# A change to a kernel

A Trainium2 kernel in Tile for eight cores. Each change is traced through the code before it is run; then its result is given, and at the end why.

## The inputs

From the reference program:

~~~python
D_MODEL = 1024
BATCH = 1
SEQ = 1024
DEPTH = 1
ML_WIDTH = D_MODEL // 2
ML_HEADS = 4
ML_HEAD_DIM = ML_WIDTH // ML_HEADS
ML_CHUNK = 128
G_WIDTH = D_MODEL // 4
G_HEADS = 4
G_HEAD_DIM = G_WIDTH // G_HEADS
G_CHUNK = 128
C_WIDTH = D_MODEL // 4
C_GROUPS = 4
CONV_WIDTH = 31
MIX_WIDTH = ML_WIDTH + G_WIDTH + C_WIDTH
P_IN = 4 * ML_WIDTH + 2 * ML_HEADS + 2 * G_WIDTH + 2 * C_WIDTH
N_EXPERTS = 16
N_GROUPS = 4
EXPERTS_PER_GROUP = N_EXPERTS // N_GROUPS
TOP_K = 2
D_EXPERT = D_MODEL // 2
DEEPNORM_ALPHA = (2.0 * DEPTH) ** 0.25
DEEPNORM_BETA = (8.0 * DEPTH) ** -0.25
LN_EPS = 1e-5
kernel_name = "hybrid_mlstm_gmlp_conv_groupmoe_deepnorm"
~~~

The reference program's inputs, by name, type and shape, before any split over the cores:

~~~text
x: bfloat16 [1, 1024, 1024]
w_in: bfloat16 [1, 1024, 3080]
b_in: bfloat16 [1, 3080]
mlstm_norm_w: bfloat16 [1, 512]
gmlp_norm_w: bfloat16 [1, 256]
gmlp_norm_b: bfloat16 [1, 256]
gmlp_ws: bfloat16 [1, 4, 128, 128]
gmlp_bs: bfloat16 [1, 4, 128]
conv_w: bfloat16 [1, 31, 256]
conv_b: bfloat16 [1, 256]
conv_norm_w: bfloat16 [1, 256]
conv_norm_b: bfloat16 [1, 256]
w_out: bfloat16 [1, 1024, 1024]
ln1_w: bfloat16 [1, 1024]
ln1_b: bfloat16 [1, 1024]
router_w: bfloat16 [1024, 16]
router_b: bfloat16 [16]
w_gate: bfloat16 [1, 16, 1024, 512]
w_up: bfloat16 [1, 16, 1024, 512]
w_down: bfloat16 [1, 16, 512, 1024]
ln2_w: bfloat16 [1, 1024]
ln2_b: bfloat16 [1, 1024]
~~~

## The kernel

This version passes the check below. Parts that the changes do not touch are left out, as marked.

~~~python
from concourse import bass, mybir
BF = mybir.dt.bfloat16
F32 = mybir.dt.float32
U32 = mybir.dt.uint32
I32 = mybir.dt.int32
ALU = mybir.AluOpType
ACTF = mybir.ActivationFunctionType
AX = mybir.AxisListType
ALPHA = 2.0 ** 0.25
GROUPS = [list(range(8))]
BIG = 1.0e30
def input_shard_spec():
    half = (None, None, None, "hbm")
    return {"w_gate": half, "w_up": half, "w_down": (None, None, "hbm", None)}
def bc(ap, shape):
    return ap.to_broadcast(shape)
def kernel(tc, ins, outs):
    build(tc, ins, outs, None)
def build(tc, ins, outs, stage):
# ... lines 20 to 23 left out
    pid_sp = nc.sync.partition_id()
    from contextlib import ExitStack
    ctx = ExitStack()
    with ctx:
        cst = ctx.enter_context(tc.sbuf_pool(name="cst", bufs=1))
        wk = ctx.enter_context(tc.sbuf_pool(name="wk", bufs=1))
        ps = ctx.enter_context(tc.psum_pool(name="ps", bufs=8))
        def psum(shape, dt=F32, name="ps"):
            return ps.tile(shape, dt, name=name, tag="ps")
        x = ins["x"][0]
# ... lines 34 to 91 stand in the diff
        gp.memset(idf[:], 0.0)
        gp.affine_select(out=idf[:], in_=idf[:], compare_op=ALU.not_equal, fill=1.0, base=0,
                         pattern=[[-1, 128]], channel_multiplier=1)
        nc.vector.tensor_copy(idb[:], idf[:])
        onesf = cst.tile([128, 128], F32, name="onesf")
        gp.memset(onesf[:], 1.0)
        triu = cst.tile([128, 128], F32, name="triu")
        gp.affine_select(out=triu[:], in_=onesf[:], compare_op=ALU.is_ge, fill=0.0, base=0,
                         pattern=[[1, 128]], channel_multiplier=-1)
        ntriu = cst.tile([128, 128], F32, name="ntriu")
        nc.vector.tensor_scalar_mul(ntriu[:], triu[:], -1.0)
        bigm = cst.tile([128, 128], F32, name="bigm")
        nc.vector.tensor_scalar(bigm[:], triu[:], -BIG, BIG, ALU.mult, ALU.add)
        onesb = cst.tile([1, 512], BF, name="onesb")
        nc.vector.memset(onesb[:], 1.0)
        one1 = cst.tile([1, 1], F32, name="one1")
        nc.vector.memset(one1[:], 1.0)
        cmk = cst.tile([128, 8, 8], F32, name="cmk")
        gp.memset(cmk[:], 1.0)
        gp.affine_select(out=cmk[:], in_=cmk[:], compare_op=ALU.is_ge, fill=0.0, base=-1,
                         pattern=[[1, 8], [-1, 8]], channel_multiplier=0)
        maskr = cst.tile([128, 1, 8], F32, name="maskr")
        nc.vector.tensor_copy(maskr[:], cmk[:, bass.ds(pid_v, 1), :])
        rst = cst.tile([128, 32], F32, name="rst")
        nc.vector.memset(rst[:], 1.0)
        nc.vector.memset(rst[:].rearrange("p (h r) -> p h r", r=8)[:, :, 0:1], 0.0)
        nhalf = cst.tile([128, 4], F32, name="nhalf")
        nc.vector.memset(nhalf[:], -0.5)
        iota16 = cst.tile([128, 16], F32, name="iota16")
        gp.iota(iota16[:], pattern=[[1, 16]], base=0, channel_multiplier=0,
                allow_small_or_imprecise_dtypes=True)
        def iota(shape, pattern, mult, base=0, dt=F32, name="io"):
            t = cst.tile(shape, dt, name=name)
            gp.iota(t[:], pattern=pattern, base=base, channel_multiplier=mult, allow_small_or_imprecise_dtypes=True)
            return t
        io128 = iota([128, 128], [[1, 128]], 0, dt=BF, name="io128")
        io8 = iota([128, 8], [[1, 8]], 0, name="io8")
        kio = iota([128, 11], [[1, 11]], 0, name="kio")
        sval = iota([128, 8], [[128, 8]], 1, name="sval")
        thr = iota([128, 11, 3], [[128, 11], [-128, 3]], 0, name="thr")
        thx = cst.tile([128, 11, 3], F32, name="thx")
# ... lines 133 to 138 stand in the diff
            t = wk.tile([128, n], F32, name=name)
            gp.tensor_scalar(t[:], var_ap, eps, None, ALU.add)
            gp.tensor_tensor(t[:], t[:], nhalf[:, 0:n], ALU.pow)
            return t
        xT = wk.tile([128, 8, 160], BF, name="xT")
        for hf in range(2):
            pt = psum([128, 4, 160], BF)
            for j in range(4):
                k = hf * 4 + j
                nc.tensor.transpose(pt[:, j, 32:160], xo[:, k * 128:(k + 1) * 128], idb[:])
                nc.tensor.transpose(pt[:, j, 0:32], xh[:, k * 128:(k + 1) * 128], idb[0:32, 0:32])
            (nc.vector.tensor_copy if hf == 0 else nc.scalar.copy)(xT[:, hf * 4:hf * 4 + 4, :], pt[:])
        cwT = cst.tile([128, 2, 31], F32, name="cwT")
        wsT = cst.tile([128, 4, 128], BF, name="wsT")
        bsT = cst.tile([128, 4], F32, name="bsT")
        pt = psum([128, 2, 32], BF)
        for g in range(2):
            nc.tensor.transpose(pt[:, g, 0:31], cw_r[:, g * 128:(g + 1) * 128], idb[0:31, 0:31])
        nc.scalar.mul(cwT[:], pt[:, :, 0:31], 0.5)
        pt = psum([128, 512], BF)
        for h in range(4):
            nc.tensor.transpose(pt[:, h * 128:(h + 1) * 128], ws_r[:, h, :], idb[:])
        nc.vector.tensor_tensor(wsT[:], pt[:].rearrange("p (h t) -> p h t", h=4),
                                bc(triu[:].unsqueeze(1), [128, 4, 128]), ALU.mult)
        pt = psum([128, 4], BF)
        nc.tensor.transpose(pt[:, 0:4], bs_r[:], idb[0:4, 0:4])
# ... lines 165 to 172 stand in the diff
            for k in range(8):
# ... lines 174 to 181 stand in the diff
        nc.vector.scalar_tensor_tensor(nab[:], ifs[:, 4:8], -1.0, ifs[:, 4:8], ALU.mult, ALU.min)
        ex = wk.tile([128, 4], F32, name="ex")
        nc.scalar.activation(ex[:], nab[:], ACTF.Exp)
        ln = wk.tile([128, 4], F32, name="ln")
        nc.scalar.activation(ln[:], ex[:], ACTF.Ln, bias=1.0)
        lf = wk.tile([128, 4], F32, name="lf")
        nc.vector.scalar_tensor_tensor(lf[:], ifs[:, 4:8], 0.0, ln[:], ALU.min, ALU.subtract)
        pR = psum([128, 4, 128])
        for h in range(4):
            nc.tensor.matmul(pR[:, h, :], lhsT=bc(lf[:, h:h + 1], [128, 128]), rhs=ntriu[:], start=True, stop=False)
            nc.tensor.matmul(pR[:, h, :], lhsT=bc(ifs[:, h:h + 1], [128, 128]), rhs=idf[:], start=False, stop=True)
        pb = psum([128, 8])
# ... lines 194 to 197 left out
        R = wk.tile([128, 4, 128], F32, name="R", tag="RR")
        nc.scalar.copy(R[:], pR[:])
# ... lines 200 to 202 left out
        for h in range(4):
            nc.vector.tensor_tensor_scan(cm[:, h, :], R[:, h, :], R[:, h, :], -3.0e38, ALU.max, ALU.max)
        wls = wk.tile([128, 4], F32, name="wls")
        nc.vector.tensor_sub(wls[:], rcol[:], cm[:, :, 127])
        wl = wk.tile([128, 4], F32, name="wl")
        nc.scalar.activation(wl[:], wls[:], ACTF.Exp)
        mT = wk.tile([128, 4, 128], F32, name="mT", tag="MT")
        nc.vector.tensor_tensor(mT[:], cm[:], bc(bigm[:].unsqueeze(1), [128, 4, 128]), ALU.add)
        ET = wk.tile([128, 4, 128], F32, name="ET", tag="ET")
        for h in range(4):
            nc.scalar.activation(ET[:, h, :], mT[:, h, :], ACTF.Exp, bias=rcol[:, h:h + 1], scale=-1.0)
        prm = psum([128, 4])
        for h in range(4):
            nc.tensor.matmul(prm[:, h:h + 1], lhsT=cm[0:1, h, :], rhs=one1[:], start=True, stop=True)
        rmax = wk.tile([128, 4], F32, name="rmax")
        nc.vector.tensor_copy(rmax[:], prm[:])
        p_k = proj_tok(wk_, 0, 512, 512)
# ... lines 220 to 247 stand in the diff
            nc.tensor.transpose(pt[:, h, :], ksb[:, h * 128:(h + 1) * 128], idb[:])
        nc.vector.tensor_copy(kT[:], pt[:])
        p_q = psum([128, 4, 128])
        for h in range(4):
            nc.tensor.matmul(p_q[:, h, :], lhsT=brow[:, h * 128:(h + 1) * 128], rhs=onesb[:, 0:128],
                             start=True, stop=False)
            for k in range(8):
                nc.tensor.matmul(p_q[:, h, :], lhsT=wq_[:, k, h * 128:(h + 1) * 128], rhs=xT[:, k, 32:160],
                                 start=False, stop=(k == 7))
        qT = wk.tile([128, 4, 128], BF, name="qT")
        nc.scalar.copy(qT[:], p_q[:])
        pS = psum([128, 4, 128])
        for h in range(4):
# ... lines 261 to 273 stand in the diff
        nc.vector.bn_stats(bst[:], ug[:, 256:512])
        mv = wk.tile([128, 2], F32, name="mv")
        nc.vector.bn_aggr(mv[:], bst[:])
        rsg = rstd_of(mv[:, 1:2], 1e-5, 1, "rsg")
        z1 = wk.tile([128, 256], F32, name="z1", tag="RR")
        nc.vector.tensor_scalar(z1[:], ug[:, 256:512], mv[:, 0:1], rsg[:], ALU.subtract, ALU.mult)
        gp.tensor_tensor(z1[:], z1[:], gnw[:], ALU.mult)
        zb = wk.tile([128, 256], BF, name="zb")
        gp.tensor_tensor(zb[:], z1[:], gnb[:], ALU.add)
        pz = psum([128, 4, 64])
# ... lines 284 to 286 left out
        for h in range(4):
            nc.vector.scalar_tensor_tensor(hc[:, 512 + h * 64:512 + (h + 1) * 64], pz[:, h, :], bsT[:, h:h + 1],
                                           ug[:, h * 64:(h + 1) * 64], ALU.add, ALU.mult)
        cT = wk.tile([128, 2, 160], BF, name="cT")
        for g in range(2):
            pa = psum([128, 160])
            pbb = psum([128, 160])
            for (p, off) in ((pa, 0), (pbb, 256)):
                c0 = off + g * 128
                nc.tensor.matmul(p[:], lhsT=brow[:, 2568 + c0:2568 + c0 + 128], rhs=onesb[:, 0:160],
                                 start=True, stop=False)
                for k in range(8):
                    nc.tensor.matmul(p[:], lhsT=wc_[:, k, c0:c0 + 128], rhs=xT[:, k, :],
# ... lines 300 to 302 left out
            nc.vector.scalar_tensor_tensor(cT[:, g, :], th[:], 1.0, pa[:], ALU.add, ALU.mult)
            nc.vector.tensor_scalar(cT[:, g, 0:32], cT[:, g, 0:32], maskr[:, 0, 0:1], None, ALU.mult)
        pcv = psum([128, 256])
        for g in range(2):
            nc.tensor.matmul(pcv[:, g * 128:(g + 1) * 128], lhsT=onesb[:, 0:128],
                             rhs=cb_row[:, g * 128:(g + 1) * 128], start=True, stop=False)
            for j in range(31):
                nc.tensor.matmul(pcv[:, g * 128:(g + 1) * 128], lhsT=cT[:, g, 2 + j:130 + j],
                                 rhs=diag[:, g, j, :], start=False, stop=(j == 30))
        bst2 = wk.tile([128, 6], F32, name="bst2")
        nc.vector.bn_stats(bst2[:], pcv[:])
# ... lines 314 to 316 left out
        c1 = wk.tile([128, 256], F32, name="c1", tag="MT")
        nc.vector.tensor_scalar(c1[:], pcv[:], mv2[:, 0:1], rsc[:], ALU.subtract, ALU.mult)
        gp.tensor_tensor(c1[:], c1[:], cnw[:], ALU.mult)
        gp.tensor_tensor(c1[:], c1[:], cnb[:], ALU.add)
        c2 = wk.tile([128, 256], F32, name="c2", tag="ET")
        nc.scalar.activation(c2[:], c1[:], ACTF.Tanh, scale=0.5)
        nc.vector.tensor_scalar(c2[:], c2[:], 0.5, 0.5, ALU.mult, ALU.add)
        nc.vector.tensor_tensor(hc[:, 768:1024], c2[:], c1[:], ALU.mult)
        p_o = proj_tok(wo_, 0, 512, 1536)
        og = wk.tile([128, 512], F32, name="og")
# ... lines 327 to 333 stand in the diff
        nc.vector.tensor_tensor(gm[:], ag[:, :, 4:8].rearrange("p r h -> p h r"), mrb, ALU.mult)
        gsc = wk.tile([128, 32], F32, name="gsc")
        nc.vector.tensor_tensor_scan(gsc[:], rst[:], gm[:].rearrange("p h r -> p (h r)"), 0.0, ALU.mult, ALU.add)
        gsc3 = gsc[:].rearrange("p (h r) -> p h r", r=8)
        tot = gsc3[:, :, 7]
        nc.vector.tensor_tensor(am[:], ag[:, :, 0:4].rearrange("p r h -> p h r"), gsc3, ALU.subtract)
        nc.vector.tensor_tensor(am[:], am[:], bc(gsc3[:, :, 7:8], [128, 4, 8]), ALU.add)
        nc.vector.tensor_tensor(am[:], am[:], mrb, ALU.mult)
        pen = wk.tile([128, 1, 8], F32, name="pen")
        nc.vector.tensor_scalar(pen[:], maskr[:], BIG, -BIG, ALU.mult, ALU.add)
        nc.vector.tensor_tensor(am[:], am[:], bc(pen[:], [128, 4, 8]), ALU.add)
        M = wk.tile([128, 4], F32, name="M")
        nc.vector.reduce_max(M[:], am[:], axis=AX.X)
        nc.vector.tensor_tensor(M[:], M[:], tot, ALU.max)
        nc.vector.tensor_tensor(am[:], am[:], bc(M[:].unsqueeze(2), [128, 4, 8]), ALU.subtract)
        wt = wk.tile([128, 4, 8], F32, name="wt")
        nc.scalar.activation(wt[:], am[:], ACTF.Exp)
        mm = wk.tile([128, 4], F32, name="mm")
        nc.vector.tensor_tensor(mm[:], rmax[:], M[:], ALU.max)
        f12 = wk.tile([128, 3, 4], F32, name="f12")
        nc.vector.tensor_sub(f12[:, 0, :], rmax[:], mm[:])
# ... lines 355 to 370 stand in the diff
                    nc.tensor.matmul(pn[:, j, :], lhsT=qT[:, h, :], rhs=sst[:, r, h, :], start=(r == 0), stop=(r == 7))
            for j in range(2):
                h = hf * 2 + j
                nc.vector.scalar_tensor_tensor(num[:, h, :], pn[:, j, :], f12[:, 1, h:h + 1], nloc[:, h, :],
                                               ALU.mult, ALU.add)
        den = wk.tile([128, 4], F32, name="den")
        nc.vector.scalar_tensor_tensor(den[:], num[:, :, 128], -1.0, num[:, :, 128], ALU.mult, ALU.max)
        nc.vector.tensor_tensor(den[:], den[:], f12[:, 2, :], ALU.max)
        rden = wk.tile([128, 4], F32, name="rden")
        nc.vector.reciprocal(rden[:], den[:])
        bs4 = wk.tile([128, 4, 6], F32, name="bs4")
        mv4 = wk.tile([128, 4, 2], F32, name="mv4")
        for h in range(4):
            nc.vector.bn_stats(bs4[:, h, :], num[:, h, 0:128])
# ... lines 385 to 391 left out
        for h in range(4):
            nc.vector.tensor_scalar(ha[:, h, :], num[:, h, 0:128], mv4[:, h, 0:1], rs4[:, h:h + 1],
                                    ALU.subtract, ALU.mult)
        nc.vector.tensor_tensor(hc[:, 0:512], ha[:].rearrange("p h d -> p (h d)"), og[:], ALU.mult)
        hT = wk.tile([128, 8, 128], BF, name="hT", tag="XH")
        for hf in (1, 0):
            pt = psum([128, 4, 128], BF)
            for j in range(4):
                k = hf * 4 + j
                nc.tensor.transpose(pt[:, j, :], hc[:, k * 128:(k + 1) * 128], idb[:])
            (nc.vector.tensor_copy if hf == 0 else nc.scalar.copy)(hT[:, hf * 4:hf * 4 + 4, :], pt[:])
        x1 = wk.tile([128, 1024], F32, name="x1", tag="RT0")
        st1 = wk.tile([128, 2, 6], F32, name="st1")
        for n in range(2):
            py = psum([128, 512])
            for i, k in enumerate((4, 5, 6, 7, 0, 1, 2, 3)):
                nc.tensor.matmul(py[:], lhsT=hT[:, k, :], rhs=w_out[:, k, n * 512:(n + 1) * 512],
                                 start=(i == 0), stop=(i == 7))
            nc.vector.scalar_tensor_tensor(x1[:, n * 512:(n + 1) * 512], xo[:, n * 512:(n + 1) * 512], ALPHA, py[:],
                                           ALU.mult, ALU.add)
            nc.vector.bn_stats(st1[:, n, :], x1[:, n * 512:(n + 1) * 512])
        mv1 = wk.tile([128, 2], F32, name="mv1")
# ... lines 414 to 423 stand in the diff
        x1T = wk.tile([128, 8, 128], BF, name="x1T", tag="XH")
        for hf in range(2):
            pt = psum([128, 4, 128], BF)
            for j in range(4):
                k = hf * 4 + j
                nc.tensor.transpose(pt[:, j, :], x1b[:, k * 128:(k + 1) * 128], idb[:])
            (nc.vector.tensor_copy if hf == 0 else nc.scalar.copy)(x1T[:, hf * 4:hf * 4 + 4, :], pt[:])
        xall = tc.dram_tile([8, 128, 1024], BF, name="xall")
# ... lines 432 to 437 stand in the diff
            nc.tensor.matmul(pl[:], lhsT=x1T[:, k, :], rhs=rw[:, k, :], start=(k == 0), stop=(k == 7))
        sg = wk.tile([128, 16], F32, name="sg")
        nc.scalar.activation(sg[:], pl[:], ACTF.Exp, scale=-1.0)
        nc.vector.tensor_scalar(sg[:], sg[:], 1.0, None, ALU.add)
        nc.vector.reciprocal(sg[:], sg[:])
        sel = wk.tile([128, 4, 4], F32, name="sel")
        nc.vector.tensor_tensor(sel[:].rearrange("p a b -> p (a b)"), sg[:], rb[:], ALU.add)
        selp = sel[:].rearrange("p g (a b) -> p g a b", b=2)
        g3 = wk.tile([128, 4, 3], F32, name="g3")
        hi = wk.tile([128, 4, 2], F32, name="hi")
        nc.vector.tensor_tensor(g3[:, :, 0:2], selp[:, :, :, 0], selp[:, :, :, 1], ALU.add)
        nc.vector.tensor_tensor(hi[:], selp[:, :, :, 0], selp[:, :, :, 1], ALU.max)
        nc.vector.tensor_tensor(g3[:, :, 2:3], hi[:, :, 0:1], hi[:, :, 1:2], ALU.add)
        gsco = wk.tile([128, 4], F32, name="gsco")
        nc.vector.reduce_max(gsco[:], g3[:], axis=AX.X)
        gmx = wk.tile([128, 1], F32, name="gmx")
        nc.vector.reduce_max(gmx[:], gsco[:], axis=AX.X)
# ... lines 455 to 457 left out
        nc.vector.tensor_tensor_scan(ceq[:], eq[:], eq[:], 0.0, ALU.add, ALU.bypass)
        eqh = wk.tile([128, 4], F32, name="eqh")
        nc.vector.scalar_tensor_tensor(eqh[:], ceq[:], 1.0, eq[:], ALU.is_equal, ALU.mult)
        nc.vector.tensor_scalar(eq[:], eqh[:], BIG, -BIG, ALU.mult, ALU.add)
        nc.vector.tensor_tensor(sel[:], sel[:], bc(eq[:].unsqueeze(2), [128, 4, 4]), ALU.add)
# ... lines 463 to 471 left out
        nc.vector.scalar_tensor_tensor(oh[:], iota16[:], ixf[:, 1:2], oh[:], ALU.is_equal, ALU.add)
# ... lines 473 to 477 left out
        nc.vector.reduce_sum(gsum[:], gt, axis=AX.X)
# ... lines 479 to 481 left out
        with tc.collective(replica_groups=GROUPS, shared_outs=[gr[:]], sems=1) as cc:
            (rs,) = cc.sems
            inc = cc.remote_dma_broadcast_einops(gr[:], gtx[:], remote_sem=rs, repeat="R p f -> S p R f")
            cc.wait_inc(rs, inc, acquire=[gr[:]])
        ind = gr[:, :, 16:20].rearrange("p r g -> p g r")
        pc = psum([128, 2, 4, 8])
        nc.tensor.matmul(pc[:, 1], lhsT=onesf[:], rhs=ind, start=True, stop=True)
        nc.tensor.matmul(pc[:, 0], lhsT=triu[:], rhs=ind, start=True, stop=True)
        S = wk.tile([128, 32], F32, name="S")
        tots = wk.tile([128, 32], F32, name="tots")
        nc.vector.tensor_copy(tots[:], pc[:, 1].rearrange("p g r -> p (g r)"))
        nc.vector.tensor_tensor_scan(S[:], tots[:], tots[:], 0.0, ALU.add, ALU.bypass)
        q1 = wk.tile([128, 4, 8], F32, name="q1")
        q1f = q1[:].rearrange("p g r -> p (g r)")
        nc.vector.tensor_sub(q1f, S[:], tots[:])
        nc.vector.tensor_tensor(q1f, q1f, pc[:, 0].rearrange("p g r -> p (g r)"), ALU.add)
        nc.vector.scalar_tensor_tensor(q1[:], q1[:], -1.0, ind, ALU.add, ALU.mult)
        pos = wk.tile([128, 8], F32, name="pos")
        nc.vector.reduce_sum(pos[:], q1[:].rearrange("p g r -> p r g"), axis=AX.X)
        Bv = S[:].rearrange("p (g r) -> p g r", r=8)[:, 0:3, 7]
# ... lines 502 to 511 left out
        nc.vector.tensor_tensor(OHlo[:], bc(io128[:].unsqueeze(1), [128, 8, 128]),
                                bc(ub[:].unsqueeze(2), [128, 8, 128]), ALU.is_equal)
        gl = wk.tile([128, 8], F32, name="gl")
        grl = gr[:, :, 0:16].rearrange("p r (g l) -> p r g l", l=4)
        nc.vector.reduce_sum(gl[:], grl[:, :, :, bass.ds(lv, 1)].rearrange("p r g l -> p r (g l)"), axis=AX.X)
        nc.vector.tensor_scalar(gl[:], gl[:], 1.0 / ALPHA, None, ALU.mult)
# ... lines 518 to 520 left out
        nc.vector.tensor_sub(W4[:, :, 3], gl[:], W4[:, :, 2])
        OHhi = wk.tile([128, 8, 8], F32, name="OHhi")
        nc.vector.tensor_tensor(OHhi[:], bc(io8[:].unsqueeze(1), [128, 8, 8]),
                                bc(uf[:, 1].unsqueeze(2), [128, 8, 8]), ALU.is_equal)
        V = wk.tile([128, 8, 4, 8], BF, name="V")
        nc.vector.tensor_tensor(V[:], bc(OHhi[:].unsqueeze(2), [128, 8, 4, 8]),
                                bc(W4[:].unsqueeze(3), [128, 8, 4, 8]), ALU.mult)
        pinv = psum([128, 4, 8])
        for r in range(8):
            nc.tensor.matmul(pinv[:], lhsT=OHlo[:, r, :], rhs=V[:, r], start=(r == 0), stop=(r == 7))
        inv = wk.tile([128, 8], F32, name="inv")
        nc.vector.tensor_copy(inv[:], pinv[:, 0])
        idx = wk.tile([128, 8], U32, name="idx")
        nc.vector.scalar_tensor_tensor(idx[:], pinv[:, 1], 128.0, inv[:], ALU.mult, ALU.add)
        xs = wk.tile([128, 8, 1024], BF, name="xs", tag="A")
        xrows = xall.rearrange("r p f -> (r p) f")
        for t in range(8):
            gp.indirect_dma_start(out=xs[:, t, :], out_offset=None, in_=xrows,
                                  in_offset=bass.IndirectOffsetOnAxis(ap=idx[:, t:t + 1], axis=0))
        nb = wk.tile([128, 11, 3], F32, name="nb")
        itf = wk.tile([128, 4, 12], F32, name="itf")
        nc.vector.memset(itf[:], 0.0)
        nc.vector.tensor_tensor(nb[:], thr[:], bc(Bv.unsqueeze(1), [128, 11, 3]), ALU.is_gt)
        til, grp = itf[:, 0, 0:11], itf[:, 1, 0:11]
        nc.vector.reduce_sum(grp, nb[:], axis=AX.X)
        nc.vector.tensor_sub(til, kio[:], grp)
        nc.vector.tensor_scalar(itf[:, 2, 0:11], til, 3.0, None, ALU.min)
        nc.vector.tensor_scalar(itf[:, 3, 0:11], til, -4.0, 0.0, ALU.add, ALU.max)
        iti = wk.tile([1, 4, 12], I32, name="iti")
        nc.vector.tensor_copy(iti[:], itf[0:1])
        fl = wk.tile([128, 2, 11], F32, name="fl")
        nc.vector.tensor_scalar(fl[:, 0], til, 3.5, None, ALU.is_lt)
# ... lines 553 to 555 left out
        nc.vector.tensor_tensor(gs[:], gs[:], pinv[:, 3], ALU.add)
        sg3 = wk.tile([128, 8, 3], F32, name="sg3")
        nc.vector.tensor_tensor(sg3[:], bc(sval[:].unsqueeze(2), [128, 8, 3]), bc(Bv.unsqueeze(1), [128, 8, 3]), ALU.is_ge)
        gid = wk.tile([128, 8], F32, name="gid")
        nc.vector.reduce_sum(gid[:], sg3[:], axis=AX.X)
        k1 = wk.tile([128, 11, 8], F32, name="k1")
        k2 = wk.tile([128, 11, 8], F32, name="k2")
        nc.vector.tensor_tensor(k1[:], bc(til.unsqueeze(2), [128, 11, 8]), bc(io8[:].unsqueeze(1), [128, 11, 8]), ALU.is_equal)
        nc.vector.tensor_tensor(k2[:], bc(grp.unsqueeze(2), [128, 11, 8]), bc(gid[:].unsqueeze(1), [128, 11, 8]), ALU.is_equal)
        nc.vector.tensor_tensor(k1[:], k1[:], k2[:], ALU.mult)
        nc.vector.tensor_tensor(k1[:], k1[:], bc(gs[:].unsqueeze(1), [128, 11, 8]), ALU.mult)
        gk = wk.tile([128, 11], F32, name="gk")
        nc.vector.reduce_sum(gk[:], k1[:], axis=AX.X)
        dsc = tc.dram_tile([128, 8], U32, name="dsc")
        nc.sync.dma_start(out=dsc, in_=idx[:])
# ... lines 571 to 578 stand in the diff
            for hf in range(2):
                pt = psum([128, 4, 128], BF)
                for j in range(4):
                    k = hf * 4 + j
                    nc.tensor.transpose(pt[:, j, :], xs[:, t, k * 128:(k + 1) * 128], idb[:])
                (nc.vector.tensor_copy if hf == 0 else nc.scalar.copy)(xsT[:, t, hf * 4:hf * 4 + 4, :], pt[:])
            nc.vector.tensor_scalar(yAB[t // 4][:, t % 4, :], xs[:, t, :], 0.125, None, ALU.mult)
        def gate_up(i):
            tr = nc.tensor.value_load(iti[0:1, 0, i:i + 1], min_val=max(0, i - 3), max_val=min(i, 7))
            gr_ = nc.tensor.value_load(iti[0:1, 1, i:i + 1], min_val=0, max_val=3)
            p = psum([128, 512])
            for k in range(8):
                nc.tensor.matmul(p[:], lhsT=xsT[:, bass.ds(tr, 1), k, :].squeeze(1),
                                 rhs=wgu[:, bass.ds(gr_, 1), k, :].squeeze(1), start=(k == 0), stop=(k == 7))
            sl = wk.tile([128, 256], F32, name="sl", tag="SL%d" % (i % 2))
            nc.scalar.activation(sl[:], p[:, 0:256], ACTF.Silu)
# ... lines 595 to 606 stand in the diff
                for j in range(2):
                    nc.tensor.matmul(py[:], lhsT=hdT[:, j, :],
                                     rhs=wd[:, bass.ds(gr_, 1), j, n * 512:(n + 1) * 512].squeeze(1),
                                     start=(j == 0), stop=(j == 1))
                pys.append(py)
            for half in range(2):
                if (half == 0 and i > 6) or (half == 1 and i < 4):
                    continue
                yt = yAB[half]
                dr = nc.vector.value_load(iti[0:1, 2 + half, i:i + 1], min_val=0, max_val=3)
                for n in range(2):
                    dst = yt[:, bass.ds(dr, 1), n * 512:(n + 1) * 512].squeeze(1)
                    if 4 <= i <= 6:
                        nc.vector.scalar_tensor_tensor(dst, pys[n][:], fl[:, half, i:i + 1], dst, ALU.mult, ALU.add)
                    else:
# ... lines 622 to 651 stand in the diff
                inc = cc.remote_dma_broadcast_einops(dst, ob[:], remote_sem=rs, repeat="R p f -> S p R f")
                cc.wait_inc(rs, inc, acquire=[dst])
        load_tile(0)
        load_tile(1)
        load_tile(2)
# ... lines 657 to 673 stand in the diff
~~~

## The check

Each version is built for the chip and then run in the instruction-level simulator with its race detector on. The run must end, and the outputs must be finite and agree with the reference within bounds. A version can fail by a data race, a semaphore race, a deadlock, NaN or inf, wrong values, a read of memory that it has not written, or a refusal by the build. The simulator fills memory that was never written with NaN and refuses most reads of bytes that still belong to an earlier tile. Tile gives a tile its slot at its first write; tiles of one tag take their slots in the order in which the code first writes them, while other ready work may be reordered; a deadlock over slots is found when the kernel is built. The race detector takes semaphore waits and drains, with what follows from them, as order. Queue order serves between TensorE's matmuls and transposes, except in the row-tile case below; on another engine it does not order a compute instruction's write after an earlier compute instruction's read, whatever the distance. It also counts as data races, when nothing orders them, two engines on one PSUM bank and 32-partition quadrant, reads included; two matmuls from different row tiles of one tiling mode into one bank and quadrant; and two Pool instructions in which different Q7 cores both read or both write the same 16 partitions, the cores being counted from each operand's start partition. A wait on an engine's compute instruction covers its earlier compute instructions. Most reads of SBUF or PSUM bytes last written under another tensor's name are refused, padding included.

## Change 1, to the kernel above

~~~diff
--- before.py
+++ after.py
@@ -34,58 +34,70 @@
         w_in = ins["w_in"][0].rearrange("(k p) c -> p k c", p=128)
         xo = wk.tile([128, 1024], BF, name="xo")
         xh = wk.tile([32, 1024], BF, name="xh", tag="XH")
+        brow = cst.tile([1, 3080], BF, name="brow")
+        cw_r = cst.tile([31, 256], BF, name="cw_r")
         nc.sync.dma_start(out=xo[:], in_=x[bass.ds(pid_sp * 128, 128), :])
         pv = nc.sync.snap((pid_sp * 128 + 992) % 1024)
+        nc.scalar.dma_start(out=brow[:], in_=ins["b_in"][:, :])
+        wif = wk.tile([128, 8, 8], BF, name="wif")
+        nc.scalar.dma_start(out=wif[:], in_=w_in[:, :, 2048:2056])
         nc.sync.dma_start(out=xh[:], in_=x[bass.ds(pv, 32), :])
-        brow = cst.tile([1, 3080], BF, name="brow")
-        nc.scalar.dma_start(out=brow[:], in_=ins["b_in"][:, :])
-        def wload(name, c0, c1):
-            t = wk.tile([128, 8, c1 - c0], BF, name=name, tag={"w3": "YA", "wo_": "YB"}[name])
-            nc.sync.dma_start(out=t[:], in_=w_in[:, :, c0:c1])
-            return t
-        w3 = wload("w3", 2048, 2568)
+        nc.scalar.dma_start(out=cw_r[:], in_=ins["conv_w"][0])
         wkv = wk.tile([128, 2, 8, 512], BF, name="wkv", tag="A")
         wqc = wk.tile([128, 2, 8, 512], BF, name="wqc", tag="B")
         wk_, wv_, wq_, wc_ = wkv[:, 0], wkv[:, 1], wqc[:, 0], wqc[:, 1]
-        for (t, c0) in ((wk_, 512), (wv_, 1024), (wq_, 0), (wc_, 2568)):
-            nc.sync.dma_start(out=t, in_=w_in[:, :, c0:c0 + 512])
-        wo_ = wload("wo_", 1536, 2048)
+        wgm = wk.tile([128, 8, 512], BF, name="wgm", tag="YA")
+        wo_ = wk.tile([128, 8, 512], BF, name="wo_", tag="YB")
         w_out = wk.tile([128, 8, 1024], BF, name="w_out", tag="D")
-        nc.sync.dma_start(out=w_out[:], in_=ins["w_out"][0].rearrange("(k p) c -> p k c", p=128))
-        cw_r = cst.tile([31, 256], BF, name="cw_r")
-        nc.scalar.dma_start(out=cw_r[:], in_=ins["conv_w"][0])
+        w_ov = ins["w_out"][0].rearrange("(k p) c -> p k c", p=128)
+        def wload(t, c0, n=512):
+            return nc.sync.dma_start(out=t, in_=w_in[:, :, c0:c0 + n])
+        wload(wk_, 512)
+        wload(wv_, 1024)
+        wload(wq_, 0)
+        late = [wload(wgm[:], 2056), wload(wc_, 2568), wload(wo_[:], 1536)]
+        late.append(nc.sync.dma_start(out=w_out[:, 4:8], in_=w_ov[:, 4:8]))
+        late.append(nc.sync.dma_start(out=w_out[:, 0:4], in_=w_ov[:, 0:4]))
         cb_row = cst.tile([1, 256], BF, name="cb_row")
         nc.scalar.dma_start(out=cb_row[:], in_=ins["conv_b"][:, :])
+        bs_r = cst.tile([4, 128], BF, name="bs_r")
+        nc.scalar.dma_start(out=bs_r[:], in_=ins["gmlp_bs"][0])
         ws_r = cst.tile([128, 4, 128], BF, name="ws_r")
         nc.scalar.dma_start(out=ws_r[:], in_=ins["gmlp_ws"][0].rearrange("h t s -> t h s"))
-        bs_r = cst.tile([4, 128], BF, name="bs_r")
-        nc.scalar.dma_start(out=bs_r[:], in_=ins["gmlp_bs"][0])
         rw = cst.tile([128, 8, 16], BF, name="rw")
         nc.scalar.dma_start(out=rw[:], in_=ins["router_w"].rearrange("(k p) e -> p k e", p=128))
         def bcast_load(name, ap, n, eng):
             t = cst.tile([128, n], BF, name=name)
-            eng.dma_start(out=t[:], in_=ap.partition_broadcast(128))
+            d = eng.dma_start(out=t[:], in_=ap.partition_broadcast(128))
+            late.append(d)
             return t
-        gnw = bcast_load("gnw", ins["gmlp_norm_w"][0], 256, nc.scalar)
-        gnb = bcast_load("gnb", ins["gmlp_norm_b"][0], 256, nc.scalar)
-        mnw = bcast_load("mnw", ins["mlstm_norm_w"][0], 512, nc.scalar)
-        cnw = bcast_load("cnw", ins["conv_norm_w"][0], 256, nc.scalar)
-        cnb = bcast_load("cnb", ins["conv_norm_b"][0], 256, nc.scalar)
-        rb = bcast_load("rb", ins["router_b"][:], 16, nc.scalar)
+        gnw = bcast_load("gnw", ins["gmlp_norm_w"][0], 256, nc.sync)
+        gnb = bcast_load("gnb", ins["gmlp_norm_b"][0], 256, nc.sync)
+        mnw = bcast_load("mnw", ins["mlstm_norm_w"][0], 512, nc.sync)
+        cnw = bcast_load("cnw", ins["conv_norm_w"][0], 256, nc.sync)
+        cnb = bcast_load("cnb", ins["conv_norm_b"][0], 256, nc.sync)
+        rb = bcast_load("rb", ins["router_b"][:], 16, nc.sync)
         l1w = bcast_load("l1w", ins["ln1_w"][0], 1024, nc.sync)
         l1b = bcast_load("l1b", ins["ln1_b"][0], 1024, nc.sync)
-        l2w = bcast_load("l2w", ins["ln2_w"][0], 1024, nc.sync)
-        l2b = bcast_load("l2b", ins["ln2_b"][0], 1024, nc.sync)
         lsp = nc.sync.snap(pid_sp // 2)
         wgu = wk.tile([128, 4, 8, 512], BF, name="wgu")
         wd = wk.tile([128, 4, 2, 1024], BF, name="wd")
         wgv = ins["w_gate"][0].rearrange("(g l) (k p) f -> g l p k f", l=4, p=128)
         wuv = ins["w_up"][0].rearrange("(g l) (k p) f -> g l p k f", l=4, p=128)
         wdv = ins["w_down"][0].rearrange("(g l) (k p) c -> g l p k c", l=4, p=128)
+        eloads = []
         for g in range(4):
-            nc.sync.dma_start(out=wgu[:, g, :, 0:256], in_=wgv[g, bass.ds(lsp, 1)].squeeze(0))
-            nc.sync.dma_start(out=wgu[:, g, :, 256:512], in_=wuv[g, bass.ds(lsp, 1)].squeeze(0))
-            nc.sync.dma_start(out=wd[:, g], in_=wdv[g, bass.ds(lsp, 1)].squeeze(0))
+            eloads.append(nc.sync.dma_start(out=wgu[:, g, :, 0:256], in_=wgv[g, bass.ds(lsp, 1)].squeeze(0)))
+            eloads.append(nc.sync.dma_start(out=wgu[:, g, :, 256:512], in_=wuv[g, bass.ds(lsp, 1)].squeeze(0)))
+        for g in range(4):
+            eloads.append(nc.sync.dma_start(out=wd[:, g], in_=wdv[g, bass.ds(lsp, 1)].squeeze(0)))
+        l2w = bcast_load("l2w", ins["ln2_w"][0], 1024, nc.sync)
+        l2b = bcast_load("l2b", ins["ln2_b"][0], 1024, nc.sync)
+        def gate(dmas, after):
+            for d in dmas:
+                tc.add_manual_dep(d.ins, after.ins.name,
+                                  mybir.DependencyInfo(mybir.DependencyClass.Sync, mybir.DependencyReason.DATA),
+                                  reason="load order")
         gp = nc.gpsimd
         idf = cst.tile([128, 128], F32, name="idf")
         idb = cst.tile([128, 128], BF, name="idb")
@@ -133,6 +145,14 @@
         nc.vector.tensor_scalar(thx[:], thr[:], 1024.0, 0.5, ALU.is_ge, ALU.mult)
         nc.vector.tensor_add(thr[:], thr[:], thx[:])
         W4 = cst.tile([128, 8, 4], F32, name="W4")
+        fold = cst.tile([128, 4, 64], BF, name="fold")
+        nc.vector.tensor_copy(fold[:].rearrange("p b (e a) -> p b e a", a=16)[:, 0, 0, :], idf[:, 0:16])
+        for j in range(1, 8):
+            nc.vector.tensor_add(fold[:, 0, 0:16], fold[:, 0, 0:16], idf[:, j * 16:(j + 1) * 16])
+        nc.vector.memset(fold[:, 0, 16:64], 0.0)
+        nc.vector.memset(fold[:, 1:4, :], 0.0)
+        for b in range(1, 4):
+            nc.vector.tensor_copy(fold[:, b, b * 16:(b + 1) * 16], fold[:, 0, 0:16])
         gp.iota(W4[:, :, 0:1], pattern=[[0, 8], [0, 1]], base=0, channel_multiplier=1, allow_small_or_imprecise_dtypes=True)
         gp.iota(W4[:, :, 1:2], pattern=[[1, 8], [0, 1]], base=0, channel_multiplier=0, allow_small_or_imprecise_dtypes=True)
         def rstd_of(var_ap, eps, n, name):
@@ -165,8 +185,10 @@
         nc.scalar.copy(bsT[:], pt[:])
         diag = wk.tile([128, 2, 31, 128], BF, name="diag", tag="C")
         for g in range(2):
-            gp.tensor_tensor(diag[:, g], bc(idb[:].unsqueeze(1), [128, 31, 128]),
-                             bc(cwT[:, g, :].unsqueeze(2), [128, 31, 128]), ALU.mult)
+            for j0 in range(0, 31, 8):
+                n = min(8, 31 - j0)
+                gp.tensor_tensor(diag[:, g, j0:j0 + n], bc(idb[:].unsqueeze(1), [128, n, 128]),
+                                 bc(cwT[:, g, j0:j0 + n].unsqueeze(2), [128, n, 128]), ALU.mult)
         def proj_tok(wt, c0, n, b0):
             p = psum([128, n])
             nc.tensor.matmul(p[:], lhsT=onesb[:, 0:128], rhs=brow[:, b0:b0 + n], start=True, stop=False)
@@ -174,8 +196,8 @@
                 nc.tensor.matmul(p[:], lhsT=xT[:, k, 32:160], rhs=wt[:, k, c0:c0 + n],
                                  start=False, stop=(k == 7))
             return p
-        p_if = proj_tok(w3, 0, 8, 2048)
-        p_g = proj_tok(w3, 8, 512, 2056)
+        nc.scalar.preload_act_table_set("natural_log_exp_and_others")
+        p_if = proj_tok(wif, 0, 8, 2048)
         ifs = wk.tile([128, 8], F32, name="ifs")
         nc.vector.tensor_copy(ifs[:], p_if[:])
         nab = wk.tile([128, 4], F32, name="nab")
@@ -220,28 +242,37 @@
         ksb = wk.tile([128, 512], BF, name="ksb")
         nc.scalar.mul(ksb[:], p_k[:], 128.0 ** -0.5)
         p_v = proj_tok(wv_, 0, 512, 1024)
-        vx = wk.tile([128, 4, 129], BF, name="vx")
-        nc.vector.memset(vx[:, :, 128:129], 1.0)
+        vx = wk.tile([128, 4, 130], BF, name="vx")
+        nc.vector.memset(vx[:, :, 128:130], 1.0)
         nc.scalar.copy(vx[:, :, 0:128], p_v[:].rearrange("p (h d) -> p h d", h=4))
-        wvx = wk.tile([128, 4, 129], BF, name="wvx")
-        nc.vector.tensor_tensor(wvx[:], vx[:], bc(wl[:].unsqueeze(2), [128, 4, 129]), ALU.mult)
-        snd = wk.tile([128, 532], BF, name="snd")
-        sndv = snd[:, 0:516].rearrange("p (h d) -> p h d", h=4)
+        wvx = wk.tile([128, 4, 130], BF, name="wvx")
+        nc.vector.tensor_tensor(wvx[:], vx[:], bc(wl[:].unsqueeze(2), [128, 4, 130]), ALU.mult)
+        snd = wk.tile([128, 536], BF, name="snd")
+        sndv = snd[:, 0:520].rearrange("p (h d) -> p h d", h=4)
         for hf in range(2):
-            pc = psum([128, 2, 129])
+            pc = psum([128, 2, 130])
             for j in range(2):
                 h = hf * 2 + j
                 nc.tensor.matmul(pc[:, j, :], lhsT=ksb[:, h * 128:(h + 1) * 128], rhs=wvx[:, h, :],
                                  start=True, stop=True)
             nc.vector.tensor_copy(sndv[:, hf * 2:hf * 2 + 2, :], pc[:])
-        sc8 = snd[:, 516:532].bitcast(F32)
+        sc8 = snd[:, 520:536].bitcast(F32)
         nc.vector.tensor_add(sc8[:, 0:4], bg[:, 4:8], cm[:, :, 127])
         nc.vector.tensor_copy(sc8[:, 4:8], bg[:, 4:8])
-        st = wk.tile([128, 8, 532], BF, name="st", tag="YA")
+        gmark = wk.tile([1, 8], F32, name="gmark")
+        def after_send(m, send):
+            tc.add_manual_dep(m.ins, send.name, NOSYNC, reason="after the send")
+        NOSYNC = mybir.DependencyInfo(mybir.DependencyClass.NoSync, mybir.DependencyReason.DATA)
+        st = wk.tile([128, 8, 536], BF, name="st", tag="YA")
         with tc.collective(replica_groups=GROUPS, shared_outs=[st[:]], sems=1) as cc:
             (rs,) = cc.sems
             inc = cc.remote_dma_broadcast_einops(st[:], snd[:], remote_sem=rs, repeat="R p f -> S p R f")
+            send = nc.cur_bb.bb.instructions[-1]
+            print(type(send))
+            mark = gp.memset(gmark[:, 0:1], 0.0)
+            after_send(mark, send)
             cc.wait_inc(rs, inc, acquire=[st[:]])
+        gate(late, mark)
         kT = wk.tile([128, 4, 128], BF, name="kT")
         pt = psum([128, 4, 128], BF)
         for h in range(4):
@@ -261,13 +292,14 @@
             nc.tensor.matmul(pS[:, h, :], lhsT=kT[:, h, :], rhs=qT[:, h, :], start=True, stop=True)
         PT = wk.tile([128, 4, 128], BF, name="PT")
         nc.vector.tensor_tensor(PT[:], pS[:], ET[:], ALU.mult)
-        nloc = wk.tile([128, 4, 129], F32, name="nloc")
+        nloc = wk.tile([128, 4, 130], F32, name="nloc")
         for hf in range(2):
-            pn = psum([128, 2, 129])
+            pn = psum([128, 2, 130])
             for j in range(2):
                 h = hf * 2 + j
                 nc.tensor.matmul(pn[:, j, :], lhsT=PT[:, h, :], rhs=vx[:, h, :], start=True, stop=True)
             nc.scalar.copy(nloc[:, hf * 2:hf * 2 + 2, :], pn[:])
+        p_g = proj_tok(wgm, 0, 512, 2056)
         ug = wk.tile([128, 512], F32, name="ug", tag="XH")
         nc.scalar.activation(ug[:], p_g[:], ACTF.Gelu_apprx_tanh)
         bst = wk.tile([128, 6], F32, name="bst")
@@ -327,7 +359,7 @@
         nc.scalar.activation(og[:], p_o[:], ACTF.Tanh, scale=0.5)
         nc.vector.tensor_scalar(og[:], og[:], 0.5, 0.5, ALU.mult, ALU.add)
         gp.tensor_tensor(og[:], og[:], mnw[:], ALU.mult)
-        ag = st[:, :, 516:532].bitcast(F32)
+        ag = st[:, :, 520:536].bitcast(F32)
         am = wk.tile([128, 4, 8], F32, name="am")
         gm = wk.tile([128, 4, 8], F32, name="gm")
         mrb = bc(maskr[:], [128, 4, 8])
@@ -355,16 +387,19 @@
         nc.vector.tensor_sub(f12[:, 1, :], M[:], mm[:])
         nc.vector.scalar_tensor_tensor(f12[:, 2, :], bg[:, 0:4], -1.0, mm[:], ALU.mult, ALU.subtract)
         nc.scalar.activation(f12[:], f12[:], ACTF.Exp)
-        sst = wk.tile([128, 8, 4, 129], BF, name="sst", tag="C")
-        stv = st[:, :, 0:516].rearrange("p r (h d) -> p r h d", h=4)
-        for h in range(4):
-            eng = nc.vector if h < 2 else nc.gpsimd
-            eng.tensor_tensor(sst[:, :, h, :], stv[:, :, h, :],
-                              bc(wt[:, h, :].unsqueeze(2), [128, 8, 129]), ALU.mult)
-        num = wk.tile([128, 4, 129], F32, name="num")
-        nc.vector.tensor_tensor(nloc[:], nloc[:], bc(f12[:, 0, :].unsqueeze(2), [128, 4, 129]), ALU.mult)
+        sst = wk.tile([128, 8, 4, 130], BF, name="sst", tag="C")
+        stv = st[:, :, 0:520].rearrange("p r (h d) -> p r h d", h=4)
+        gp.tensor_tensor(sst[:, :, 3, :], stv[:, :, 3, :], bc(wt[:, 3, :].unsqueeze(2), [128, 8, 130]), ALU.mult)
+        for h in range(3):
+            for r in range(8):
+                if h < 2:
+                    nc.vector.tensor_scalar(sst[:, r, h, :], stv[:, r, h, :], wt[:, h, r:r + 1], None, ALU.mult)
+                else:
+                    nc.scalar.mul(sst[:, r, h, :], stv[:, r, h, :], wt[:, h, r:r + 1])
+        num = wk.tile([128, 4, 130], F32, name="num")
+        nc.vector.tensor_tensor(nloc[:], nloc[:], bc(f12[:, 0, :].unsqueeze(2), [128, 4, 130]), ALU.mult)
         for hf in range(2):
-            pn = psum([128, 2, 129])
+            pn = psum([128, 2, 130])
             for j in range(2):
                 h = hf * 2 + j
                 for r in range(8):
@@ -414,10 +449,10 @@
         nc.vector.bn_aggr(mv1[:], st1[:].rearrange("p a b -> p (a b)"))
         rs1 = rstd_of(mv1[:, 1:2], 1e-5, 1, "rs1")
         x1b = wk.tile([128, 1024], BF, name="x1b", tag="XB")
-        nc.vector.tensor_scalar(x1[:], x1[:], mv1[:, 0:1], rs1[:], ALU.subtract, ALU.mult)
-        nc.vector.tensor_tensor(x1[:], x1[:], l1w[:], ALU.mult)
-        nc.vector.tensor_tensor(x1[:], x1[:], l1b[:], ALU.add)
-        nc.vector.tensor_copy(x1b[:], x1[:])
+        for n in range(2):
+            c = slice(n * 512, (n + 1) * 512)
+            nc.vector.scalar_tensor_tensor(x1[:, c], x1[:, c], mv1[:, 0:1], l1w[:, c], ALU.subtract, ALU.mult)
+            nc.vector.scalar_tensor_tensor(x1b[:, c], x1[:, c], rs1[:], l1b[:, c], ALU.mult, ALU.add)
         if stage == "x1":
             store_debug(nc, out, x1b)
             return
@@ -432,6 +467,11 @@
         with tc.collective(replica_groups=GROUPS, shared_outs=[xall], sems=1) as cc:
             (rs,) = cc.sems
             inc = cc.remote_dma_broadcast_einops(xall, x1b[:], remote_sem=rs, repeat="R p f -> S R p f")
+            send = nc.cur_bb.bb.instructions[-1]
+            print(type(send))
+            mark = gp.memset(gmark[:, 1:2], 0.0)
+            after_send(mark, send)
+            gate(eloads[4:], mark)
             cc.wait_inc(rs, inc, acquire=[xall])
         pl = psum([128, 16])
         for k in range(8):
@@ -571,8 +611,7 @@
         idx2 = wk.tile([128, 8], U32, name="idx2")
         dv = dsc.rearrange("(r a) t -> t a r", a=16)
         for t in range(8):
-            p0 = (t // 4) * 64 + t % 4
-            nc.sync.dma_start(out=idx2[p0:p0 + 61:4, :], in_=dv[t])
+            nc.sync.dma_start(out=idx2[t * 16:(t + 1) * 16, :], in_=dv[t])
         xsT = wk.tile([128, 8, 8, 128], BF, name="xsT", tag="D")
         yAB = [wk.tile([128, 4, 1024], BF, name="yA", tag="YA"), wk.tile([128, 4, 1024], BF, name="yB", tag="YB")]
         def load_tile(t):
@@ -595,12 +634,14 @@
             hd = wk.tile([128, 256], BF, name="hd", tag="HD%d" % (i % 2))
             nc.vector.scalar_tensor_tensor(hd[:], sl[:], gk[:, i:i + 1], p[:, 256:512], ALU.mult, ALU.mult)
             return hd, gr_
-        def down(i, hd, gr_):
+        def turn(i, hd, gr_):
             pt = psum([128, 2, 128], BF)
             for j in range(2):
                 nc.tensor.transpose(pt[:, j, :], hd[:, j * 128:(j + 1) * 128], idb[:])
             hdT = wk.tile([128, 2, 128], BF, name="hdT", tag="HT%d" % (i % 2))
             nc.scalar.copy(hdT[:], pt[:])
+            return hdT, gr_
+        def down(i, hdT, gr_):
             pys = []
             for n in range(2):
                 py = psum([128, 512])
@@ -622,30 +663,32 @@
                         nc.vector.tensor_tensor(dst, pys[n][:], dst, ALU.add)
         orr = wk.tile([128, 8, 1024], BF, name="orr", tag="A")
         def finish_half(half):
-            yr = wk.tile([64, 8, 1024], BF, name="yr%d" % half, tag="C" if half else "B")
+            yr = wk.tile([128, 4, 1024], BF, name="yr%d" % half, tag="C" if half else "B")
             with tc.collective(replica_groups=GROUPS, shared_outs=[yr[:]], sems=1) as cc:
                 (rs,) = cc.sems
                 inc = cc.remote_dma_broadcast_einops(yr[:], yAB[half][:], remote_sem=rs,
-                                                     rearrange="R (S a) b c -> S (a b) R c")
+                                                     rearrange="R (S a) b c -> S (R a) b c")
                 cc.wait_inc(rs, inc, acquire=[yr[:]])
-            r2 = wk.tile([64, 1024], F32, name="r2%d" % half, tag="RT%d" % half)
             st2 = wk.tile([64, 2, 6], F32, name="st2%d" % half)
+            pys = []
             for n in range(2):
                 py = psum([64, 512])
-                for r in range(8):
-                    nc.tensor.matmul(py[:], lhsT=idb[0:64, 0:64], rhs=yr[:, r, n * 512:(n + 1) * 512],
-                                     start=(r == 0), stop=(r == 7))
-                nc.vector.tensor_scalar(r2[:, n * 512:(n + 1) * 512], py[:], ALPHA, None, ALU.mult)
-                nc.vector.bn_stats(st2[:, n, :], r2[:, n * 512:(n + 1) * 512])
+                for b in range(4):
+                    nc.tensor.matmul(py[:], lhsT=fold[:, b, :], rhs=yr[:, b, n * 512:(n + 1) * 512],
+                                     start=(b == 0), stop=(b == 3))
+                nc.vector.bn_stats(st2[:, n, :], py[:])
+                pys.append(py)
             mvz = wk.tile([64, 2], F32, name="mvz%d" % half)
             nc.vector.bn_aggr(mvz[:], st2[:].rearrange("p a b -> p (a b)"))
             rs2 = wk.tile([64, 1], F32, name="rs2%d" % half)
-            gp.tensor_scalar(rs2[:], mvz[:, 1:2], 1e-5, None, ALU.add)
-            gp.tensor_tensor(rs2[:], rs2[:], nhalf[0:64, 0:1], ALU.pow)
+            gp.tensor_scalar(rs2[:], mvz[:, 1:2], ALPHA * ALPHA, 1e-5, ALU.mult, ALU.add)
+            gp.tensor_scalar(rs2[:], rs2[:], -0.5, ALPHA, ALU.pow, ALU.mult)
+            r2 = wk.tile([64, 1024], F32, name="r2%d" % half, tag="RT%d" % half)
             ob = wk.tile([64, 1024], BF, name="ob%d" % half, tag="HC" if half else "XB")
-            nc.vector.tensor_scalar(r2[:], r2[:], mvz[:, 0:1], rs2[:], ALU.subtract, ALU.mult)
-            nc.vector.tensor_tensor(r2[:], r2[:], l2w[0:64], ALU.mult)
-            nc.vector.tensor_tensor(ob[:], r2[:], l2b[0:64], ALU.add)
+            for n in range(2):
+                c = slice(n * 512, (n + 1) * 512)
+                nc.vector.scalar_tensor_tensor(r2[:, c], pys[n][:], mvz[:, 0:1], l2w[0:64, c], ALU.subtract, ALU.mult)
+                nc.vector.scalar_tensor_tensor(ob[:, c], r2[:, c], rs2[:], l2b[0:64, c], ALU.mult, ALU.add)
             dst = orr[half * 64:half * 64 + 64]
             with tc.collective(replica_groups=GROUPS, shared_outs=[dst], sems=1) as cc:
                 (rs,) = cc.sems
@@ -657,17 +700,21 @@
         prev = None
         for i in range(11):
             cur = gate_up(i)
-            if i + 3 < 8:
-                load_tile(i + 3)
             if prev is not None:
                 down(i - 1, *prev)
                 if i - 1 == 6:
                     finish_half(0)
-            prev = cur
+            if i + 3 < 8:
+                load_tile(i + 3)
+            prev = turn(i, *cur)
         down(10, *prev)
         finish_half(1)
+        sc = []
         for R in range(8):
-            gp.indirect_dma_start(out=out[0], out_offset=bass.IndirectOffsetOnAxis(ap=idx2[:, R:R + 1], axis=0),
-                                  in_=orr[:, R, :], in_offset=None)
+            d = gp.indirect_dma_start(out=out[0], out_offset=bass.IndirectOffsetOnAxis(ap=idx2[:, R:R + 1], axis=0),
+                                      in_=orr[:, R, :], in_offset=None)
+            for o in sc:
+                tc.declare_no_dep(d.ins, o.ins, reason="rows are distinct")
+            sc.append(d)
 def store_debug(nc, out, t):
     nc.sync.dma_start(out=out[0, 0:128, :], in_=t[:])
~~~

### Trace

1. The diff, hunk by hunk.
 - Loads: `brow` and `cw_r` are allocated earlier. `w3` splits into `wif` (own tag) and `wgm` (tag "YA", [128, 8, 512] BF). `w_out` loads in halves. A list `late` and a list `eloads` collect DMAs, and `gate` adds Sync edges.
 - `fold` [128, 4, 64] is built. `diag` is built in runs of 8. `p_if` reads `wif`. A table preload is added.
 - 129 becomes 130 in `vx`, `wvx`, `snd`, `st`, `nloc`, `sst` and `num`; 532 becomes 536.
 - In the first collective, `send` is read and `mark` writes `gmark`; then `gate(late, mark)` runs.
 - `p_g` moves to after `nloc`.
 - `ag` and `sst` get new columns and engines. LN1 is fused. `gate(eloads[4:], mark)` is added in the `xall` collective.
 - `idx2` rows, `turn`/`down`, `finish_half` (`yr` [128, 4, 1024]), the loop order, and `declare_no_dep` on the scatter change.

2. Widths. Four heads of 130 are 520 columns; 16 more give 536. `sc8 = snd[:, 520:536].bitcast(F32)` is 8 floats starting at byte 1040, a multiple of 4. `ag` reads the same columns. `vx[:, :, 128:130]` is set to 1.0, so column 129 is written, and `wvx`, `pc`, `nloc` and `num` carry it. A `pc` tile of 2 x 130 x 4 = 1040 bytes stays in one bank. `snd` is fully written: 0:520 in two halves, then 520:524 and 524:528 as floats, covering all 536 bf16 columns. This closes.

3. `fold`. The view `[:, 0, 0, :]` is block 0, columns 0:16. After j = 1..7 it holds 1 where p mod 16 = column. Columns 16:64 of block 0 and blocks 1..3 are zeroed, then block b gets the copy at b*16. So matmul b sends partition R*16+a to output row b*16+a, summed over the eight R. The exchange writes `R (S a) b c -> S (R a) b c`: rank S gets its 16 rows from each sender at R*16+a, which fits. For half 0, b = 3, the output row is 48+a; `idx2[t * 16:(t + 1) * 16]` at t = 3 is rows 48..63. For t = 7 it is 112..127, half 1, b = 3. The numbering agrees.

4. LN2. `bn_stats` reads `py` unscaled. The scaled variance is ALPHA² times it, and `rs2` = (ALPHA²·var + 1e-5)^-0.5·ALPHA. Then (py − mean)·l2w·rs2 + l2b equals the earlier result. Each vector op has one PSUM tensor and [64, 1] scalars. LN1 has the same algebra with `rs1`. Both close.

5. `diag` runs: j0 = 0, 8, 16, 24 with n = 8, 8, 8, 7, covering 31. All columns are written before the conv matmuls. The `sst` product for h = 3 is on Pool, h = 0, 1 on Vector and h = 2 on Scalar, all SBUF, disjoint columns. Closed.

6. The load order. The edges: `after_send` calls `tc.add_manual_dep(m.ins, send.name, ...)` with the reason "after the send", so the first argument is the instruction that is held and the named one goes first. `gate` calls `tc.add_manual_dep(d.ins, after.ins.name, ...)`, so every DMA in `late` is held until `mark` completes. `late[0]` is `wload(wgm[:], 2056)`, the only write of `wgm`. Hence: `wgm` load after `mark`, and `mark` after `send`.

7. Can the send go ahead before `wgm` is loaded? It writes `st[:]` on the ranks, and `st = wk.tile([128, 8, 536], BF, name="st", tag="YA")`. `wgm` is `tag="YA"` as well, and the pool is `wk` with `bufs=1`: one slot. Tiles of one tag are first written in code order. `wgm`'s first write stands in the load block, `st`'s in the collective. So `st` can get the slot only after `wgm` was written and its last reader has finished.

8. Who reads `wgm` last? `p_g = proj_tok(wgm, 0, 512, 2056)`, now below the `nloc` loop. Previously the reader `proj_tok(w3, 8, 512, 2056)` stood ahead of the collective and the `w3` load was held by nothing. Could reordering help? `p_g` does not need `st`, so without the gate it could be taken early and release the slot. With the gate its input is not loaded until after `mark`.

9. By hand: the slot YA is empty at the start. `wgm` load: waits for `mark`. `mark` (Pool memset of `gmark[:, 0:1]`): waits for `send`. `send`: waits for `st` to hold slot YA. `st`: waits for the release of `wgm`, which waits for the eight k matmuls of `p_g`. Those wait for the `wgm` load. The chain returns to its start. If `wgm` were given the slot before its wait were satisfied, the release would still need `p_g`, so the cycle stands either way.

10. Could `nc.cur_bb.bb.instructions[-1]` be something other than the write of `st`? It is read directly after the broadcast call, so the last traced instruction belongs to that call, and the code names it `send`. The reason strings and the name `after_send` agree on direction. The printed lines give no escape.

11. Other members of `late`. `wc_` shares `wqc` (tag "B") with `wq_`, and nothing of tag "B" is needed before the send. `wo_` is first in "YB", whose next tile is `yB`. `w_out` is first in "D", followed by `xsT`. None of these closes a cycle. `eloads[4:]` waits on the `xall` send, which needs `x1b` but no expert weight: no cycle. `l2w` stands behind them in the code but is needed only at the end.

12. The tail. `turn(i)` writes `hdT` with tags HT0/HT1 alternately while `down(i - 1)` reads the other, and at most one `hdT` is outstanding when the next is made. `load_tile(i + 3)` still precedes `gate_up(i + 3)`: at i = 0 it loads tile 3, at i = 4 tile 7. The scatters declared independent rely on distinct rows in `idx2`, which is the inverse of a placement; no duplicate appears in the printed lines.

13. Weighing. The arithmetic, layout and new operands hold. The slot YA cycle (`wgm` load, `mark`, `send`, `st`, `wgm` release, `p_g`) depends on no timing and would be met while slots are assigned at build, ahead of any race or value. The forecast is a deadlock.

Verdict before the run: it deadlocks (chance of passing: 4 in 100).

### Result

The version was refused by the build.

~~~text
AssertionError: tensor_scalar on nc.gpsimd: op0=pow and op1=mult must each be one of bypass, add, subtract, mult, max, min, is_equal, is_gt, is_ge, is_le, is_lt, the Pool engine's TENSOR_SCALAR op set (neuron-cc: NCC_IXCG966 "Instruction engine check failed (Pool)"; a bit-vector op pair is a Vector-engine-only form there, NCC_IBIR766). not_equal and the bit-vector ops run on nc.vector.tensor_scalar; divide, pow, mod and abs_max on neither engine's tensor_scalar
~~~

## Trying a fix

The message names op0=pow with op1=mult in a Pool `tensor_scalar`. Only `gp.tensor_scalar(rs2[:], rs2[:], -0.5, ALPHA, ALU.pow, ALU.mult)` in `finish_half`, set off by the LN2 rewrite, matches. The power must return to `tensor_tensor` with `nhalf`, as `rstd_of` has it, with ALPHA as a separate multiply; the Vector `tensor_scalar` refuses pow too. This refusal comes while the code is traced, before slots are assigned, so the cycle of steps 6 to 9 is untouched and is mended too. `wgm` needs a slot that the send does not wait for. Tag "A" serves: `wkv` fills 16384 bytes, `wgm` needs 8192, and `p_k` and `p_v` finish with `wkv` before the send. The load moves below `p_v`, still gated, and `st` becomes the first tile of "YA".

~~~diff
--- before.py
+++ after.py
@@ -47,5 +47,4 @@
         wqc = wk.tile([128, 2, 8, 512], BF, name="wqc", tag="B")
         wk_, wv_, wq_, wc_ = wkv[:, 0], wkv[:, 1], wqc[:, 0], wqc[:, 1]
-        wgm = wk.tile([128, 8, 512], BF, name="wgm", tag="YA")
         wo_ = wk.tile([128, 8, 512], BF, name="wo_", tag="YB")
         w_out = wk.tile([128, 8, 1024], BF, name="w_out", tag="D")
@@ -56,5 +55,5 @@
         wload(wv_, 1024)
         wload(wq_, 0)
-        late = [wload(wgm[:], 2056), wload(wc_, 2568), wload(wo_[:], 1536)]
+        late = [wload(wc_, 2568), wload(wo_[:], 1536)]
         late.append(nc.sync.dma_start(out=w_out[:, 4:8], in_=w_ov[:, 4:8]))
         late.append(nc.sync.dma_start(out=w_out[:, 0:4], in_=w_ov[:, 0:4]))
@@ -243,4 +242,6 @@
         nc.scalar.mul(ksb[:], p_k[:], 128.0 ** -0.5)
         p_v = proj_tok(wv_, 0, 512, 1024)
+        wgm = wk.tile([128, 8, 512], BF, name="wgm", tag="A")
+        late.append(wload(wgm[:], 2056))
         vx = wk.tile([128, 4, 130], BF, name="vx")
         nc.vector.memset(vx[:, :, 128:130], 1.0)
@@ -683,5 +684,6 @@
             rs2 = wk.tile([64, 1], F32, name="rs2%d" % half)
             gp.tensor_scalar(rs2[:], mvz[:, 1:2], ALPHA * ALPHA, 1e-5, ALU.mult, ALU.add)
-            gp.tensor_scalar(rs2[:], rs2[:], -0.5, ALPHA, ALU.pow, ALU.mult)
+            gp.tensor_tensor(rs2[:], rs2[:], nhalf[0:64, 0:1], ALU.pow)
+            gp.tensor_scalar(rs2[:], rs2[:], ALPHA, None, ALU.mult)
             r2 = wk.tile([64, 1024], F32, name="r2%d" % half, tag="RT%d" % half)
             ob = wk.tile([64, 1024], BF, name="ob%d" % half, tag="HC" if half else "XB")
~~~

The power takes a form that the passing kernel used, and `rs2` keeps its value. The chain now runs `p_v`, send, `mark`, `wgm` load, `p_g`, then `xs` in slot "A", with no return. No slot grows. What remains is what the refusal hid: the manual edges when instructions are ordered, the total of SBUF with `fold` and `wif`, and races around the undeclared scatter order. These leave the odds near even. Chance of passing: 57 in 100.

The patched version passed the check.

The run confirms that the `pow` refusal is gone and that the rest of the change, with `wgm` moved to tag "A", passes; the patched version was not run on a chip. The patch cures the fault and keeps the change. The move of `wgm` was not run alone, so the slot cycle is not proven. It gives up the place of the `wgm` load at the head of `late`: it now stands in the code behind the other gated loads there. That `xs` takes slot "A" after `p_g` adds no new order, since the indices of its gathers already depend on `p_g` through `ug`, `hc` and `x1b`.

## Why change 1 failed

The rule that decides is the build's own, stated in its message: the set of ops that an instruction accepts belongs to its form and its engine, so an op that is legal in `tensor_tensor` may be illegal in `tensor_scalar`. Before the change the exponent -0.5 came from the tile `nhalf`, and the power ran as a `tensor_tensor`.

On a chip. The build refuses this version, so no program exists and nothing reaches a chip.

The trace in hindsight. Step 4 went wrong. It turned the two lines into "(ALPHA²·var + 1e-5)^-0.5·ALPHA", checked the algebra and the PSUM operands of the vector ops, and closed. It did not ask whether the instruction form takes the op. The diff itself showed the warning: the removed line applied `pow` through `gp.tensor_tensor` with the `nhalf` tile, as `rstd_of` still does. Its sentence that each vector op has one PSUM tensor is loose as well: the op that writes `ob` reads only SBUF.

Step 2 has a slip that does not matter to the result. `sc8` is a float view, so `sc8[:, 0:4]` covers bf16 columns 520:528 and `sc8[:, 4:8]` covers 528:536. The ranges 520:524 and 524:528 of the trace would leave eight columns unwritten, though its conclusion that all 536 are written is right.

Step 13 repeated the error of step 4 in saying that the new operands hold, and it also ranked wrongly. The refusal is an assertion on the instruction's own ops, made while the code is traced. Tile schedules and allocates slots only on leaving its context, so the slot cycle was not reached.

The cycle of steps 6 to 9 was not run by itself. Its edge direction was read from the reason strings and the name `after_send`, not from a printed definition. The patched version removes the shared slot together with the refused op, so its pass does not show whether the cycle would have been met.

To carry over. When a change moves an op to another instruction form or another engine, as in folding a `tensor_tensor` with a constant tile into a `tensor_scalar` with immediates, check each op against what that instruction form accepts on that engine before checking the algebra. A refusal of one instruction's ops that is made while the code is traced ranks ahead of a slot deadlock, which is found only at scheduling.
